# A change to a kernel

A Trainium2 kernel in raw Bass for eight cores. Each change is traced through the code before it is run; then its result is given, and at the end why.

## The inputs

From the reference program:

~~~python
D_MODEL = 1024
BATCH = 8
SEQ = 2048
DEPTH = 4
N_MIXERS = 3
N_A_LAYERS = (DEPTH + 2) // 3
N_B_LAYERS = (DEPTH + 1) // 3
N_C_LAYERS = DEPTH // 3
A_CHUNK = 128
A_GROUPS = 8
A_WIDTH = 3 * D_MODEL
A_GROUP_DIM = A_WIDTH // A_GROUPS
B_WIDTH = D_MODEL
B_WINDOWS = (2, 4, 8, 16)
B_GROUPS = len(B_WINDOWS)
B_GROUP_DIM = B_WIDTH // B_GROUPS
C_WIDTH = D_MODEL
C_KERNEL = 31
MLP_HIDDEN = 4 * D_MODEL
EPS = 1e-6
kernel_name = "interleaved_gmlp_pool_conformer_trunk"
def setup_inputs(seed: int = 0) -> dict:
    key = jax.random.key(seed)
    ks = iter(jax.random.split(key, 32))
    def nrm(shape, scale):
        return jax.random.normal(next(ks), shape, jnp.float32) * scale
    def gain(shape, noise=0.05):
        return 1.0 + nrm(shape, noise)
    na, nb, nc = N_A_LAYERS, N_B_LAYERS, N_C_LAYERS
    return {
        "x": nrm((BATCH, SEQ, D_MODEL), 1.0),
        "norm_mix": gain((DEPTH, D_MODEL)),
        "norm_mlp": gain((DEPTH, D_MODEL)),
        "norm_final": gain((D_MODEL,)),
        "a_w_in": nrm((na, D_MODEL, 2 * A_WIDTH), D_MODEL ** -0.5),
        "a_b_in": nrm((na, 2 * A_WIDTH), 0.01),
        "a_vn_g": gain((na, A_WIDTH)),
        "a_vn_b": nrm((na, A_WIDTH), 0.01),
        "a_w_s": nrm((na, A_GROUPS, A_CHUNK, A_CHUNK), A_CHUNK ** -0.5),
        "a_b_s": gain((na, A_GROUPS, A_CHUNK), 0.1),
        "a_w_out": nrm((na, A_WIDTH, D_MODEL), A_WIDTH ** -0.5),
        "b_w_in": nrm((nb, D_MODEL, B_WIDTH), D_MODEL ** -0.5),
        "b_w_grp": nrm((nb, B_GROUPS, B_GROUP_DIM, B_GROUP_DIM), B_GROUP_DIM ** -0.5),
        "b_b_grp": nrm((nb, B_GROUPS, B_GROUP_DIM), 0.01),
        "b_scale": gain((nb, B_WIDTH), 0.1),
        "b_w_out": nrm((nb, B_WIDTH, D_MODEL), B_WIDTH ** -0.5),
        "c_w_in": nrm((nc, D_MODEL, 2 * C_WIDTH), D_MODEL ** -0.5),
        "c_w_dw": nrm((nc, C_KERNEL, C_WIDTH), C_KERNEL ** -0.5),
        "c_b_dw": nrm((nc, C_WIDTH), 0.01),
        "c_ln_g": gain((nc, C_WIDTH)),
        "c_ln_b": nrm((nc, C_WIDTH), 0.01),
        "c_w_out": nrm((nc, C_WIDTH, D_MODEL), C_WIDTH ** -0.5),
        "m_w1": nrm((DEPTH, D_MODEL, MLP_HIDDEN), D_MODEL ** -0.5),
        "m_w2": nrm((DEPTH, MLP_HIDDEN, D_MODEL), MLP_HIDDEN ** -0.5),
    }
~~~

## The kernel

This version passes the check below. Parts that the changes do not touch are left out, as marked.

~~~python
import numpy as np
from contextlib import ExitStack
import concourse.bass as bass
import concourse.mybir as mybir
from concourse.bass_utils import run_bass_kernel_spmd
F32 = mybir.dt.float32
BF16 = mybir.dt.bfloat16
AF = mybir.ActivationFunctionType
ALU = mybir.AluOpType
D = 1024
KC = 8
AW = 3072
# ... lines 13 to 80 left out
def build_blocks(inp):
    f = {n: np.asarray(inp[n], dtype=np.float32) for n in DENSE}
    out = {n: rows(f[n]) for n in ("a_w_in", "b_w_in", "b_w_out", "c_w_in", "c_w_out", "m_w1")}
    out["m_w2"] = f["m_w2"].reshape(4, 8, 4, 128, D).transpose(0, 1, 3, 2, 4).reshape(4, 8, 128, 4096)
# ... lines 85 to 107 left out
class Engine:
# ... lines 109 to 112 left out
    def wait_ge(self, key):
        if key is None or self.marks.silent:
            return
        sem, n = self.marks.at[key]
        if self.seen.get(sem, 0) < n:
            self.seen[sem] = n
            self.e.wait_ge(self.marks.sems[sem], n)
class Ring:
# ... lines 121 to 127 left out
    def take(self, use, among=None):
        slot = next(s for s in self.order if among is None or s in among)
        self.order.remove(slot)
        self.order.append(slot)
        old, self.held[slot] = self.held[slot], use
# ... lines 133 to 143 stand in the diff
    dram = {}
    def din(name, shape):
        dram[name] = nc.dram_tensor(name, list(shape), F32, kind="ExternalInput").ap()
# ... lines 147 to 159 left out
    din("m_w1", (4, 8, 128, 4096))
    din("m_w2", (4, 8, 128, 4096))
    out_d = nc.dram_tensor("out", [D, S], F32, kind="ExternalOutput").ap()
    def sb(name, shape, dt, stack=es):
        return stack.enter_context(nc.sbuf_tensor(name, list(shape), dt))
    sem_names = ["x_in%d" % i for i in range(10)] + ["pv_in", "consts", "invc", "banks", "stat_mm", "squares", "presum", "log", "inv_root",
                 "inv", "h", "mh", "relu", "hidden", "x_sum", "brow", "v_bias", "masked", "wmb", "gain_bias", "gelu_v", "v_stat",
                 "aggr", "v_root", "v_inv", "v_norm", "gelu_u", "gate", "gated", "bsp", "halo", "p", "sums", "pooled", "grp",
                 "sig", "glu", "yT", "clear", "spread", "spread_p", "toep0", "toep1", "conv", "conv2", "acc", "mean", "var", "cinv", "cent", "z", "scaled"]
# ... lines 169 to 174 left out
    xT = sb("xT", (128, KC, S), F32)
    pv = sb("pv", (128, NPCOL), F32)
    ident = sb("ident", (128, 128), F32)
    onesf = sb("onesf", (128, 128), F32)
    cmask = sb("cmask", (128, 128), F32)
    invc = sb("invc", (128, 16), F32)
    onesm = sb("onesm", (128, 128), BF16)
    epst = sb("epst", (128, 1), F32)
    ring = [sb(f"ring{i}", (128, SLOT_ELEMS), BF16) for i in range(NSLOT)]
    sqb = [sb(f"rsq{i}", (128, 512), BF16) for i in range(NSQ)]
    sqsum = sb("sqsum", (128, 512), F32)
    sdb = [sb(f"rsd{i}", (128, 512), F32) for i in range(2)]
    hTp = [sb(f"hTp{i}", (128, KC, 512), BF16) for i in range(2)]
# ... lines 188 to 197 stand in the diff
        a_v = sb("a_v", (128, 4, AW), BF16, ph)
        a_wmb = sb("a_wmb", (128, 8, 128), BF16, ph)
        a_brow = sb("a_brow", (128, AW), BF16, ph)
        a_uT = sb("a_uT", (128, ACJ, 512), BF16, ph)
        a_gt = [sb(f"a_gt{i}", (128, 512), F32, ph) for i in range(2)]
        a_stats = sb("a_stats", (128, 4, 6, 6), F32, ph)
        a_mv = sb("a_mv", (128, 4, 2), F32, ph)
        a_sdv = sb("a_sdv", (128, 4), F32, ph)
        a_nmr = sb("a_nmr", (128, 4), F32, ph)
    uTf = a_uT[:].rearrange("p a b -> p (a b)")
    def f32_view(lo):
        return uTf[:, lo * 512:(lo + 4) * 512].bitcast(F32).rearrange("p (g t) -> p g t", g=8)
    a_wst, a_wmf, a_bsb = f32_view(0), f32_view(4), f32_view(8)
    a_bvr = uTf[0:1, 12 * 512:18 * 512]
    with ExitStack() as ph:
        b_pext = [sb(f"b_pext{i}", (128, KC, 528), F32, ph) for i in range(2)]
        b_tA = sb("b_tA", (128, KC, 528), F32, ph)
        b_tB = sb("b_tB", (128, 6, 528), F32, ph)
        b_pooled = sb("b_pooled", (128, KC, 512), BF16, ph)
        b_bsp = sb("b_bsp", (128, 8), F32, ph)
        b_fx = sb("b_fx", (128, 2, 16), F32, ph)
    with ExitStack() as ph:
        c_reg = sb("c_reg", (128, 32768), BF16, ph)
        c_y = sb("c_y", (128, 2, 512), BF16, ph)
        c_sg = [sb(f"c_sg{i}", (128, 512), F32, ph) for i in range(2)]
        c_rs1 = sb("c_rs1", (128, 512), F32, ph)
# ... lines 224 to 230 left out
    c_cT = [h[:].rearrange("p a b -> p (a b)").bitcast(F32) for h in hTp]
# ... lines 232 to 235 left out
    def slot(r, use):
        return r.of.get(use, 0) if mark.silent else r.of[use]
    def bank(use):
        return banks[slot(bank_ring, use)]
    def w_slot(use, a):
        s = ring[slot(w_ring, use)]
        return s[:].rearrange("p (a b) -> p a b", a=a)
    def c_acc(dc, tt):
        return c_low[:, tt, dc, :] if tt < 2 else c_up[:, dc, tt - 2, :]
    def mlp_free(l):
        return {0: ("s", l, 3, 23), 1: ("pooled", 3, 0), 2: ("cent", 1, 7)}[l % 3]
# ... lines 247 to 253 stand in the diff
            pe.wait_ge(("drained", old))
        return banks[i]
    def pe_stat(pe, k):
        bk = pe_take(pe, ("stat", k))
        for kc in range(KC):
            pe.wait_ge(("sq", k, kc))
            keys = [("sq_taken", k, kc)] + ([("stat", k)] if kc == 7 else [])
            pe.e.matmul(bk[:], lhsT=onesm[:], rhs=sqb[slot(sq_ring, (k, kc))][:], start=(kc == 0), stop=(kc == 7)).then_inc(*up("stat_mm", *keys))
    def pe_stat_sum(pe, k):
        bk = pe_take(pe, ("stat", k))
# ... lines 264 to 304 stand in the diff
    def pe_mixer_a(pe, l):
        def bias_rows():
            for vp in range(6):
                bk = pe_take(pe, ("bv", l, vp))
                pe.wait_ge(("bvr", l))
                pe.e.matmul(bk[:], lhsT=onesm[0:1, :], rhs=a_bvr[:, vp * 512:(vp + 1) * 512], start=True, stop=True).then_inc(*up("banks", ("bv", l, vp)))
        def v_part(tt):
            for vp in range(6):
                if tt == 0 and vp == 3:
                    for half in range(2):
                        bk = pe_take(pe, ("tr", l, half))
                        pe.wait_ge(("consts",))
                        pe.wait_ge(("wst", l))
                        for j in range(4):
                            tr = pe.e.transpose(out=bk[:, j * 128:(j + 1) * 128], in_=a_wst[:, half * 4 + j, :], identity=ident[:])
                        tr.then_inc(*up("banks", ("tr", l, half)))
                if tt == 0 and vp == 5:
                    for half in range(2):
                        bk = pe_take(pe, ("rs", l, half))
                        pe.wait_ge(("wmf", l, 1))
                        pe.e.matmul(bk[:], lhsT=onesf[:], rhs=a_wmf[:, half * 4:half * 4 + 4, :], start=True, stop=True).then_inc(
                            *up("banks", ("rs", l, half)))
                for c in range(4):
                    bk = pe_take(pe, ("v", l, tt, vp, c))
                    pe.wait_ge(("w", "wv", l, tt, vp))
                    pe.wait_ge(("h", l, tt, 7))
                    w = w_slot(("wv", l, tt, vp), 8)
                    for kc in range(KC):
                        mm = pe.e.matmul(bk[:], lhsT=hTp[tt % 2][:, kc, c * 128:(c + 1) * 128], rhs=w[:, kc, :], start=(kc == 0), stop=(kc == 7))
                    keys = [("v", l, tt, vp, c)] + ([("w_used", ("wv", l, tt, vp))] if c == 3 else [])
                    mm.then_inc(*up("banks", *keys))
        def u_group(tt, cj):
            bk = pe_take(pe, ("u", l, tt, cj))
            pe.wait_ge(("w", "wu", l, tt, cj // 4))
            pe.wait_ge(("h", l, tt, 7))
            w = w_slot(("wu", l, tt, cj // 4), 8)
            for kc in range(KC):
                mm = pe.e.matmul(bk[:], lhsT=w[:, kc, cj % 4 * 128:(cj % 4 + 1) * 128], rhs=hTp[tt % 2][:, kc, :], start=(kc == 0), stop=(kc == 7))
            keys = [("u", l, tt, cj)] + ([("w_used", ("wu", l, tt, cj // 4))] if cj % 4 == 3 else [])
            mm.then_inc(*up("banks", *keys))
        def s_group(tt, cj):
            bk = pe_take(pe, ("s", l, tt, cj))
            pe.wait_ge(("wmb", l))
            pe.wait_ge(("vn", l, tt, 3))
            for c in range(4):
                mm = pe.e.matmul(bk[:, c * 128:(c + 1) * 128], lhsT=a_v[:, c, cj * 128:(cj + 1) * 128], rhs=a_wmb[:, cj // 3, :], start=True, stop=True)
            mm.then_inc(*up("banks", ("s", l, tt, cj)))
        def o_part(tt):
            for dc in range(KC):
                bk = pe_take(pe, ("o", l, tt, dc))
                pe.wait_ge(("w", "wo", l, tt, dc // 2, 0))
                pe.wait_ge(("w", "wo", l, tt, dc // 2, 1))
                ws = [w_slot(("wo", l, tt, dc // 2, h), 16) for h in range(2)]
                for cj in range(ACJ):
                    pe.wait_ge(("gu", l, tt, cj))
                    mm = pe.e.matmul(bk[:], lhsT=ws[cj // 12][:, cj % 12, dc % 2 * 128:(dc % 2 + 1) * 128], rhs=a_uT[:, cj, :],
                                     start=(cj == 0), stop=(cj == 23))
                keys = [("o", l, tt, dc)] + ([("w_used", ("wo", l, tt, dc // 2, h)) for h in range(2)] if dc % 2 else [])
                mm.then_inc(*up("banks", *keys))
                if dc == 4 and tt + 2 < NT and (l == 0 or tt):
                    pe_stat_sum(pe, ("n", l, tt + 2))
                if tt == 3 and dc in (4, 7):
                    pe_stat_sum(pe, ("m", l, dc // 7))
# ... lines 368 to 371 left out
        if l == 3:
            pe_stat_sum(pe, ("n", l, 2))
        for tt in range(NT):
            lag = 2 if tt else 8
            for cj in range(ACJ):
                u_group(tt, cj)
                if l == 0 and tt == 0 and cj == 19:
                    pe_stat_sum(pe, ("n", l, 1))
# ... lines 380 to 386 left out
    def pe_mixer_b(pe, l):
        def p_part(tt):
            for dc in range(KC):
                bk = pe_take(pe, ("p", tt, dc))
                pe.wait_ge(("w", "bi", tt, dc // 4))
                pe.wait_ge(("h", l, tt, 7))
                w = w_slot(("bi", tt, dc // 4), 8)
                for kc in range(KC):
                    mm = pe.e.matmul(bk[:], lhsT=w[:, kc, dc % 4 * 128:(dc % 4 + 1) * 128], rhs=hTp[tt % 2][:, kc, :], start=(kc == 0), stop=(kc == 7))
                keys = [("p", tt, dc)] + ([("w_used", ("bi", tt, dc // 4))] if dc % 4 == 3 else [])
                mm.then_inc(*up("banks", *keys))
                if (tt, dc) == (0, 4):
                    pe_stat_sum(pe, ("n", l, 2))
                if (tt, dc) == (1, 7):
                    pe_stat_sum(pe, ("n", l, 3))
        def g_part(tt):
            wg = w_slot(("bg", tt), 16)
            for g in (3, 2, 1, 0):
                for ec in range(2):
                    bk = pe_take(pe, ("g", tt, g, ec))
                    pe.wait_ge(("w", "bg", tt))
                    pe.wait_ge(("pooled", tt, g))
                    for kk in range(2):
                        mm = pe.e.matmul(bk[:], lhsT=wg[:, g * 2 + kk, ec * 128:(ec + 1) * 128], rhs=b_pooled[:, 2 * g + kk, :], start=(kk == 0), stop=(kk == 1))
                    keys = [("g", tt, g, ec)] + ([("w_used", ("bg", tt))] if (g, ec) == (0, 1) else [])
                    mm.then_inc(*up("banks", *keys))
        def o_part(tt, h):
            for dc in range(4 * h, 4 * h + 4):
                bk = pe_take(pe, ("bo", tt, dc))
                pe.wait_ge(("w", "bo", tt, h))
                pe.wait_ge(("y2", tt, 0))
                w = w_slot(("bo", tt, h), 8)
                for kc in range(KC):
                    mm = pe.e.matmul(bk[:], lhsT=w[:, kc, dc % 4 * 128:(dc % 4 + 1) * 128], rhs=hTp[tt % 2][:, kc, :], start=(kc == 0), stop=(kc == 7))
                keys = [("bo", tt, dc)] + ([("w_used", ("bo", tt, h))] if dc % 4 == 3 else [])
                mm.then_inc(*up("banks", *keys))
# ... lines 423 to 427 left out
        for tt in range(NT):
# ... lines 429 to 431 left out
            if tt == 2:
                pe_stat_sum(pe, ("m", l, 0))
            o_part(tt, 1)
        pe_stat_sum(pe, ("m", l, 1))
    LOW, HIGH = (0, 1, 2, 3), (4, 5, 6, 7)
    def pe_mixer_c(pe, l):
        def glu(tt):
            for dc in range(KC):
                if tt < 2 and dc == 6:
                    pe_stat_sum(pe, ("n", l, tt + 2))
                for n in ("ca", "cg"):
                    bk = pe_take(pe, (n, tt, dc))
                    pe.wait_ge(("w", n, dc // 4))
                    pe.wait_ge(("h", l, tt, 7))
                    w = w_slot((n, dc // 4), 8)
                    for kc in range(KC):
                        mm = pe.e.matmul(bk[:], lhsT=w[:, kc, dc % 4 * 128:(dc % 4 + 1) * 128], rhs=hTp[tt % 2][:, kc, :], start=(kc == 0), stop=(kc == 7))
                    mm.then_inc(*up("banks", (n, tt, dc)))
        def conv(dc):
# ... lines 451 to 454 left out
            for j in range(4):
                bk = pe_take(pe, ("cv", dc, j), LOW)
                for c in range(8):
                    w0, w1 = (w_slot((n, dc % 2), 32)[:, j * 8 + c, :] for n in ("ca", "cg"))
                    pe.e.matmul(bk[:, c * 64:(c + 1) * 64], lhsT=w0, rhs=y[:, :, j * 8 + c], start=True, stop=False)
                    mm = pe.e.matmul(bk[:, c * 64 + 1:(c + 1) * 64], lhsT=w1, rhs=y[:, 0:63, j * 8 + c], start=False, stop=True)
                keys = [("w_used", (n, dc % 2)) for n in ("ca", "cg")] if j == 3 and dc > 5 else []
                mm.then_inc(*up("banks", ("cv", dc, j), *keys))
        def stat(bm, bq, tt, dc):
            for bk, n in ((bm, "cm"), (bq, "cq")):
                pe.wait_ge(("sq", (n, tt), dc))
                keys = [("sq_taken", (n, tt), dc)] + ([(n, tt)] if dc == 7 else [])
                pe.e.matmul(bk[:], lhsT=onesm[:], rhs=sqb[slot(sq_ring, ((n, tt), dc))][:], start=(dc == 0), stop=(dc == 7)).then_inc(
                    *up("stat_mm", *keys))
        def back01(tt):
            bm, bq = pe_take(pe, ("cm", tt + 2)), pe_take(pe, ("cq", tt + 2))
            bks = [pe_take(pe, ("co", tt, dc)) for dc in range(6)]
            for kc in range(KC):
                stat(bm, bq, tt + 2, kc)
                pe.wait_ge(("z", tt, kc))
                for dc in range(6):
                    pe.wait_ge(("w", "co", dc // 4))
                    w = w_slot(("co", dc // 4), 8)
                    mm = pe.e.matmul(bks[dc][:], lhsT=w[:, kc, dc % 4 * 128:(dc % 4 + 1) * 128], rhs=hTp[tt][:, kc, :], start=(kc == 0), stop=(kc == 7))
                    if kc == 7:
                        mm.then_inc(*up("banks", ("co", tt, dc)))
            back(tt, 6)
        def back(tt, first=0):
            for dc in range(first, KC):
                bk = pe_take(pe, ("co", tt, dc))
                pe.wait_ge(("z", tt, 7))
                w = w_slot(("co", dc // 4), 8)
                for kc in range(KC):
                    mm = pe.e.matmul(bk[:], lhsT=w[:, kc, dc % 4 * 128:(dc % 4 + 1) * 128], rhs=hTp[tt % 2][:, kc, :], start=(kc == 0), stop=(kc == 7))
                keys = [("co", tt, dc)] + ([("w_used", ("co", dc // 4))] if tt == 3 and dc % 4 == 3 else [])
                mm.then_inc(*up("banks", *keys))
# ... lines 491 to 495 left out
        for dc in range(KC + 2):
            if dc < KC:
                conv(dc)
            if dc > 1:
                for tt in range(2):
                    stat(*held[tt], tt, dc - 2)
        back01(0)
        back01(1)
        pe_w1(pe, l, 0)
        pe_stat_sum(pe, ("m", l, 0))
        back(2)
        pe_w1(pe, l, 1)
        pe_stat_sum(pe, ("m", l, 1))
        back(3)
    def pe_program(e):
        pe = Engine(e, mark)
        pe.wait_ge(("consts",))
        for l in range(4):
            (pe_mixer_a, pe_mixer_b, pe_mixer_c)[l % 3](pe, l)
            pe_mlp(pe, l)
    def act_squares(act, k, tt, v):
        for kc in range(KC):
            i, old = sq_ring.take((k, kc))
            if old is not None:
                act.wait_ge(("sq_taken", *old))
            act.wait_ge(("x", kc, tt, v))
            act.e.activation(out=sqb[i][:], in_=xs(kc, tt), func=AF.Square).then_inc(*up("squares", ("sq", k, kc)))
# ... lines 523 to 529 left out
    def act_norm_inv(act, k):
        i, old = sd_ring.take(k)
        act_inv(act, k, sdb[i][:], ("sd_used", old) if old is not None else None)
    def act_norm(act, k, tt, v):
        act_squares(act, k, tt, v)
        act_norm_inv(act, k)
    def act_prep_squares(act, l, tt):
        act_squares(act, ("m", l, tt), tt, xv(l))
# ... lines 538 to 567 stand in the diff
        def v_part(tt):
            for vp in range(6):
                if tt == 0 and vp == 3:
                    act.wait_ge(("wmf", l, 1))
# ... lines 572 to 586 left out
        if l == 0:
            act_norm(act, ("n", l, 0), 0, 0)
# ... lines 589 to 595 left out
        if l == 3:
            act_norm_inv(act, ("n", l, 2))
        for tt in range(NT):
            for cj in range(ACJ):
                u_group(tt, cj)
                if l == 0 and tt == 0 and cj == 10:
                    act_squares(act, ("n", l, 1), 1, 0)
                if l == 0 and tt == 0 and cj == 19:
                    act_norm_inv(act, ("n", l, 1))
            if tt + 1 < NT:
# ... lines 606 to 612 stand in the diff
        act_prep_inv(act, l, 0)
        act_prep_inv(act, l, 1)
    def act_mixer_b(act, l):
        bs = PCOLS["b_scale"]
        def p_part(tt):
            for dc in range(KC):
# ... lines 619 to 623 left out
                if (tt, dc) == (0, 5):
                    act_norm_inv(act, ("n", l, 2))
        def y_part(tt):
            for g in (3, 2, 1, 0):
                for ec in range(2):
                    oc = 2 * g + ec
                    act.wait_ge(("g", tt, g, ec))
                    act.wait_ge(("bsp",))
                    act.wait_ge(("bo", tt - 2, 7) if tt > 1 else ("p", tt + 2, 7))
                    keys = [("y2", tt, g)] if ec else []
# ... lines 634 to 640 stand in the diff
        y_part(0)
        p_part(3)
        y_part(1)
        y_part(2)
        act_prep_squares(act, l, 0)
        y_part(3)
        act_prep_inv(act, l, 0)
        act_prep_squares(act, l, 1)
        act_prep_inv(act, l, 1)
    def act_mixer_c(act, l):
        bd, lg, lb = PCOLS["c_bdw"], PCOLS["c_lng"], PCOLS["c_lnb"]
        def glu(tt):
            for dc in range(KC):
# ... lines 654 to 660 stand in the diff
                    *up("sig", ("sig", tt, dc), ("drained", ("cg", tt, dc))))
        def evict(dc):
            for j in (0, 1):
# ... lines 664 to 675 left out
        def moments(tt):
            act.wait_ge(("cm", tt))
            act.wait_ge(("cent", tt - 2, 7) if tt > 1 else ("sd_used", ("n", l, 3)))
# ... lines 679 to 687 left out
        def ln_chunk(tt, dc):
            act.wait_ge(("nr", tt, dc))
            act.wait_ge(("co", tt - 2, 7) if tt > 1 else ("acc", 7))
            act.e.activation(out=hTp[tt % 2][:, dc, :], in_=c_nr[dc % 2][:], func=AF.Silu, bias=pv[:, lb + dc:lb + dc + 1], scale=pv[:, lg + dc:lg + dc + 1]).then_inc(
# ... lines 692 to 696 left out
        for dc in range(KC):
# ... lines 698 to 701 left out
        for tt in range(2):
# ... lines 703 to 706 left out
        for tt in range(2):
# ... lines 708 to 713 left out
        for dc in range(KC):
            ln_chunk(2, dc)
            if dc == 1:
                act_prep_squares(act, l, 0)
        act_prep_inv(act, l, 0)
        for dc in range(KC):
            ln_chunk(3, dc)
            if dc == 1:
                act_prep_squares(act, l, 1)
            if dc == 3:
                act_w1(act, l, 0)
        act_prep_inv(act, l, 1)
        act_w1(act, l, 1)
    def act_program(e):
        act = Engine(e, mark)
        act.wait_ge(("consts",))
        for l in range(4):
            (act_mixer_a, act_mixer_b, act_mixer_c)[l % 3](act, l)
            act_mlp(act, l)
    def dve_norm(dve, k, l, tt, v, dst, free):
        sd = sdb[slot(sd_ring, k)]
        g = PCOLS[f"norm_mix{l}"]
        dve.wait_ge(("inv", k))
        dve.wait_ge(("pv",))
        dve.wait_ge(free)
        for kc in range(KC):
            dve.wait_ge(("x", kc, tt, v))
            keys = [("h", l, tt, kc)] + ([("sd_used", k)] if kc == 7 else [])
            dve.e.scalar_tensor_tensor(out=dst[:, kc, :], in0=xs(kc, tt), scalar=pv[:, g + kc:g + kc + 1], in1=sd[:], op0=ALU.mult, op1=ALU.mult).then_inc(
                *up("h", *keys))
    def dve_add(dve, use, dc, tt, v):
        dve.wait_ge(use)
        dve.wait_ge(("x", dc, tt, v - 1))
        dve.e.tensor_tensor(out=xs(dc, tt), in0=bank(use)[:], in1=xs(dc, tt), op=ALU.add).then_inc(
            *up("x_sum", ("x", dc, tt, v), ("drained", use)))
# ... lines 749 to 762 stand in the diff
    def dve_prep(dve, l, tt):
        g = PCOLS[f"norm_mlp{l}"]
        dve.wait_ge(mlp_free(l) if tt < 2 else None)
        dve.wait_ge(("x", 7, tt, xv(l)))
        for kc in range(KC):
# ... lines 768 to 795 stand in the diff
        ia = l // 3
        vg, vb = PCOLS[f"a_vng{ia}"], PCOLS[f"a_vnb{ia}"]
        def v_part(tt):
            for vp in range(6):
# ... lines 800 to 816 left out
                for c in range(4):
                    bk = bank(("v", l, tt, vp, c))
                    dve.wait_ge(("v", l, tt, vp, c))
                    dve.wait_ge(("brow", l, vp))
                    dve.e.tensor_tensor(out=bk[:], in0=bk[:], in1=a_brow[:, vp * 512:(vp + 1) * 512], op=ALU.add).then_inc(*up("v_bias", ("vb", l, tt, vp, c)))
# ... lines 822 to 841 left out
        def s_group(tt, cj):
# ... lines 843 to 845 left out
            dve.e.scalar_tensor_tensor(out=gt[:].rearrange("p (a b) -> p a b", a=4), in0=bank(("s", l, tt, cj))[:].rearrange("p (a b) -> p a b", a=4),
                                       scalar=pv[:, vg + cj:vg + cj + 1], in1=a_S[:, cj:cj + 1, :].broadcast_to([128, 4, 128]), op0=ALU.mult, op1=ALU.add).then_inc(
                *up("gate", ("gate", l, tt, cj), ("drained", ("s", l, tt, cj))))
# ... lines 849 to 855 stand in the diff
        v_norm(0)
        for tt in range(NT):
            for cj in range(ACJ):
                s_group(tt, cj)
                if l == 0 and tt == 0 and cj == 14:
                    dve_norm(dve, ("n", l, 1), l, 1, v0, hTp[1], None)
# ... lines 862 to 864 left out
            if tt == 3:
                dve.wait_ge(("gate", l, 3, 23))
                dve_prep(dve, l, 0)
                dve_prep(dve, l, 1)
            for dc in range(KC):
                dve_add(dve, ("o", l, tt, dc), dc, tt, xv(l))
                if tt + 2 < NT and dc == 4:
# ... lines 872 to 878 stand in the diff
        def piece(tt, i):
            p, W = b_pext[tt % 2], 528
            if i == 0:
# ... lines 882 to 918 left out
        dve_norm(dve, ("n", l, 2), l, 2, v0, hTp[0], ("p", 0, 7))
        for i in range(8):
            piece(0, i)
        dve_norm(dve, ("n", l, 3), l, 3, v0, hTp[1], ("p", 1, 7))
        for i in range(8):
            piece(1, i)
        for tt in range(NT):
            for i in range(8):
                if tt + 2 < NT:
                    piece(tt + 2, i)
                dve_add(dve, ("bo", tt, i), i, tt, xv(l))
            if tt in (1, 2):
# ... lines 931 to 937 stand in the diff
            dve.wait_ge(("yT", tt, dc - 2) if dc > 1 else ("yT", tt - 1, dc + 6) if tt else None)
            dve.e.tensor_tensor(out=c_y[:, dc % 2, :], in0=bank(("ca", tt, dc))[:], in1=c_sg[dc % 2][:], op=ALU.mult).then_inc(
                *up("glu", ("glu", tt, dc), ("drained", ("ca", tt, dc))))
            dve.wait_ge(("glu", tt, dc))
            dve.e.transpose(out=c_yT[dc][:, tt * 16:(tt + 1) * 16, :].rearrange("p b c -> p (b c)"), in_=c_y[:, dc % 2, :]).then_inc(*up("yT", ("yT", tt, dc)))
        def clear(i):
            dve.wait_ge(("cg", 3, 3 + 4 * i))
            for n in ("ca", "cg"):
                dve.e.memset(w_slot((n, i), 32).rearrange("p a b -> p (a b)").bitcast(F32), 0.0).then_inc(*up("clear", ("clear", n, i)))
        def spread(dc, q):
            lo, hi = 32 * q, 32 * q + 32
            for part, n in enumerate(("ca", "cg")):
# ... lines 950 to 952 left out
                src = w_slot(("toep", dc), 4)[lo:hi, 2 * (dc % 2) + part, :].rearrange("p (c t) -> p c t", t=32)
                keys = [("spread", dc, q)] if part else []
                dve.e.tensor_copy(out=w_slot((n, dc % 2), 32)[lo:hi, :, lo:hi], in_=src).then_inc(*up("spread", *keys))
# ... lines 956 to 965 left out
        def ln_head(tt):
# ... lines 967 to 970 left out
            dve.e.tensor_tensor(out=tmp[:], in0=c_mean[tt % 2][:], in1=c_mean[tt % 2][:], op=ALU.mult).then_inc(*up("var", ("mm", tt)))
            dve.wait_ge(("mm", tt))
            dve.e.tensor_tensor(out=rs, in0=rs, in1=tmp[:], op=ALU.subtract).then_inc(*up("var", ("var", tt)))
        def ln_chunk(tt, dc):
# ... lines 975 to 979 left out
            dve.e.scalar_tensor_tensor(out=nr[:], in0=c_acc(dc, tt), scalar=pv[:, bd + dc:bd + dc + 1], in1=c_mean[tt % 2][:],
                                       op0=ALU.add, op1=ALU.subtract).then_inc(*up("cent", ("cent", tt, dc)))
            dve.wait_ge(("cent", tt, dc))
            dve.wait_ge(("cinv", tt))
            dve.e.tensor_tensor(out=nr[:], in0=nr[:], in1=c_rs[tt % 2], op=ALU.mult).then_inc(*up("cent", ("nr", tt, dc)))
        def back(tt):
            for dc in range(KC):
                dve_add(dve, ("co", tt, dc), dc, tt, xv(l))
        dve.wait_ge(before(l, False))
        for tt in range(NT):
# ... lines 990 to 996 left out
            if tt < 2:
                dve_norm(dve, ("n", l, tt + 2), l, tt + 2, v0, hTp[tt], ("cg", tt, 7))
# ... lines 999 to 1001 left out
        for dc in range(KC):
# ... lines 1003 to 1006 left out
        for tt in range(NT):
            if tt in (0, 2):
                ln_head(tt)
                ln_head(tt + 1)
            for dc in range(KC):
                ln_chunk(tt, dc)
                if tt == 3 and dc == 3:
                    dve_w1(dve, l, 0)
                if tt and dc == (3 if tt == 3 else 1):
                    back(tt - 1)
            if tt == 1:
                dve_prep(dve, l, 0)
            if tt == 2:
                dve_prep(dve, l, 1)
        dve_w1(dve, l, 1)
        back(3)
    def dve_program(e):
        dve = Engine(e, mark)
        for l in range(4):
            (dve_mixer_a, dve_mixer_b, dve_mixer_c)[l % 3](dve, l)
            dve_mlp(dve, l)
    def load(pool, use, src):
        i, old = w_ring.take(use)
        if old is not None:
            pool.wait_ge(("w_used", old))
        pool.e.dma_start(out=ring[i][:, 0:src.shape[-1]], in_=src, max_dma_last_dim=8192).then_inc(*up("w_in%d" % i, ("w", *use), by=16))
    def sum_squares(pool, k):
        for kc in range(1, KC):
            s = sqb[slot(sq_ring, (k, kc))]
            pool.wait_ge(("sq", k, kc))
            if kc == 1:
                pool.wait_ge(last_sum[0])
            else:
                pool.wait_ge(("part", k, kc - 1))
            keys = [("sq_taken", k, kc), ("part", k, kc)] if kc < 7 else [("sum", k)]
            if kc == 1:
                keys.append(("sq_taken", k, 0))
            pool.e.tensor_tensor(out=s[:] if kc == 7 else sqsum[:], in0=sqb[slot(sq_ring, (k, 0))][:] if kc == 1 else sqsum[:], in1=s[:], op=ALU.add).then_inc(
# ... lines 1045 to 1063 stand in the diff
    def pool_mixer_a(pool, l):
        ia = l // 3
        w_in, w_out = dram["a_w_in"][ia], dram["a_w_out"][ia]
        def v_part(tt):
            for vp in range(6):
                load(pool, ("wv", l, tt, vp), w_in[6 + vp])
                if tt == 0 and l == 3 and vp in (0, 1, 3):
                    sum_squares(pool, ("n", l, (vp + 1) // 2))
                if (l, tt, vp) == (0, 1, 1):
                    sum_squares(pool, ("n", l, 1))
        if l == 3:
            pool.wait_ge(before(2, True))
        pool.e.dma_start(out=a_bvr, in_=dram["a_b_in"][ia:ia + 1, AW:2 * AW], max_dma_last_dim=8192).then_inc(*up("bv_in%d" % ia, ("bvr", l), by=16))
# ... lines 1077 to 1080 left out
        for tt in range(NT):
            for q in range(6):
                load(pool, ("wu", l, tt, q), w_in[q])
            if tt + 1 < NT:
                v_part(tt + 1)
            for dp in range(4):
                for h in range(2):
                    load(pool, ("wo", l, tt, dp, h), w_out[dp, h])
                    if (dp, h) == (3, 0) and tt < 2 and (l == 0 or tt):
                        sum_squares(pool, ("n", l, tt + 2))
                    if (dp, h) == (3, 0) and tt == 3:
                        sum_squares(pool, ("m", l, 0))
    def pool_mixer_b(pool, l):
        def p_part(tt):
            for h in range(2):
                load(pool, ("bi", tt, h), dram["b_w_in"][0, h])
                if 2 * tt + h in (0, 1, 3, 5):
                    sum_squares(pool, ("n", l, {0: 0, 1: 1, 3: 2, 5: 3}[2 * tt + h]))
        def o_part(tt, h):
            load(pool, ("bo", tt, h), dram["b_w_out"][0, h])
        def g_part(tt):
            load(pool, ("bg", tt), dram["b_w_grp"][0])
# ... lines 1103 to 1107 left out
        for tt in range(NT):
            o_part(tt, 0)
            if tt == 3:
                sum_squares(pool, ("m", l, 0))
# ... lines 1112 to 1114 left out
    def pool_mixer_c(pool, l):
        for h in range(2):
            for n, o in (("ca", 0), ("cg", D)):
                load(pool, (n, h), dram["c_w_in"][0, o // 512 + h])
                if (n, h) != ("ca", 1):
                    sum_squares(pool, ("n", l, {("ca", 0): 0, ("cg", 0): 1, ("cg", 1): 2}[n, h]))
        i, old = w_ring.take(("toep", 0))
        pool.wait_ge(("w_used", old))
        for dc in range(KC):
            w_ring.of[("toep", dc)] = i
        def toep(dc):
            pool.wait_ge(("spread", dc - 2, 1) if dc > 1 else None)
            pool.wait_ge(("spread", dc - 2, 3) if dc > 1 else None)
            pool.e.dma_start(out=ring[i][:, dc % 2 * 2048:(dc % 2 + 1) * 2048], in_=dram["toep"][:, dc, :], max_dma_last_dim=8192).then_inc(
                *up("toep%d" % (dc % 2), ("toep", dc), by=16))
        def spread(dc, q):
            lo, hi = 32 * q, 32 * q + 32
            for part, n in enumerate(("ca", "cg")):
# ... lines 1133 to 1135 left out
                src = w_slot(("toep", dc), 4)[lo:hi, 2 * (dc % 2) + part, :].rearrange("p (c t) -> p c t", t=32)
                keys = ([("spread", dc, q)] + ([("w_used", ("toep", 0))] if dc == 7 else [])) if part else []
                if q == 0:
                    keys = keys[:1]
                pool.e.tensor_copy(out=w_slot((n, dc % 2), 32)[lo:hi, :, lo:hi], in_=src).then_inc(*up("spread_p", *keys))
        toep(0)
        toep(1)
        sum_squares(pool, ("n", l, 3))
        for dc in range(KC):
# ... lines 1145 to 1148 left out
        for h in range(2):
            load(pool, ("co", h), dram["c_w_out"][0, h])
# ... lines 1151 to 1165 left out
    def sp_program(e):
        sp = Engine(e, mark)
        def load_x(tt, after):
            sp.wait_ge(after)
            n = 1 if tt else 2
            for h in range(2 * n):
                k = 4 // n
                sp.e.dma_start(out=xT[:, h * k:h * k + k, tt * 512:(tt + 1) * 512],
                               in_=dram["x"][h * k * 128:(h + 1) * k * 128, tt * 512:(tt + 1) * 512].rearrange("(kc p) s -> p kc s", p=128)).then_inc(
                    *up("x_in%d" % (tt * 2 + 2 + h if tt else h), *[("x", h * k + j, tt, 0) for j in range(k)], by=16))
        def spatial(l):
            ia = l // 3
            sp.wait_ge(before(2, True) if l else ("inv", ("n", 0, 0)))
            sp.e.dma_start(out=a_wst, in_=dram["a_w_s"][ia].rearrange("g t s -> t g s")).then_inc(*up("ws_in%d" % ia, ("wst", l), by=16))
            sp.e.dma_start(out=a_bsb.rearrange("p g t -> p (g t)"), in_=dram["a_b_s"][ia].partition_broadcast(128)).then_inc(
                *up("bs_in%d" % ia, ("bsb", l), by=16))
        load_x(0, None)
        sp.e.dma_start(out=pv[:], in_=dram["pvec"]).then_inc(*up("pv_in", ("pv",), by=16))
# ... lines 1184 to 1188 left out
        for tt in range(NT):
# ... lines 1190 to 1193 left out
        for tt in range(NT):
# ... lines 1195 to 1227 left out
~~~

## The check

Each version is built for the chip and then run in the instruction-level simulator with its race detector on. The run must end, and the outputs must be finite and agree with the reference within bounds. A version can fail by a data race, a semaphore race, a deadlock, NaN or inf, wrong values, a read of memory that it has not written, or a refusal by the build. The simulator fills memory that was never written with NaN and refuses most reads of bytes that still belong to an earlier tile.

## Change 1, to the kernel above

~~~diff
--- before.py
+++ after.py
@@ -133,11 +133,11 @@
         self.of[use] = slot
         return slot, old
 NT = 4
-UNITS = [(2 * q + e, 2 * p + j) for q in range(4) for p in range(2) for e in range(2) for j in range(2)]
+UNITS = [(q, tt) for q in range(4) for tt in range(4)]
 S = 512 * NT
 PHASES = ("a0", "m0", "b1", "m1", "c2", "m2", "a3", "m3")
-def xv(l, fb=None):
-    return 9 * l + (1 if fb is None else 2 + fb)
+def xv(l, q=None):
+    return 5 * l + (1 if q is None else 2 + q)
 def build_program():
     nc = bass.Bass("TRN2", target_bir_lowering=False)
     es = ExitStack()
@@ -188,10 +188,11 @@
     banks = [es.enter_context(nc.psum_tensor(f"bank{i}", [128, 512], F32)) for i in range(8)]
     with ExitStack() as ph:
         m_rs01 = sb("m_rs01", (128, 2, 512), F32, ph)
-        m_aT = [sb(f"m_aT{i}", (128, 4, 512), BF16, ph) for i in range(2)]
+        m_aT0 = sb("m_aT0", (128, 8, 512), BF16, ph)
         m_rl = [sb(f"m_rl{i}", (128, 512), F32, ph) for i in range(2)]
         h_all = [sb(f"m_hT{i}", (128, KC, 512), BF16, ph) for i in range(2)] + hTp
         m_rs23 = sb("m_rs23", (128, 2, 512), F32, ph)
+        m_aT = [m_aT0, sb("m_aT1", (128, 8, 512), BF16, ph)]
     m_rstd = [m_rs01[:, 0, :], m_rs01[:, 1, :], m_rs23[:, 0, :], m_rs23[:, 1, :]]
     with ExitStack() as ph:
         a_S = sb("a_S", (128, ACJ, 128), F32, ph)
@@ -247,7 +248,7 @@
     def before(l, mlp):
         if mlp:
             return ("x", 7, 3, xv(l))
-        return ("x", 7, 3, xv(l - 1, 7)) if l else None
+        return ("x", 7, 3, xv(l - 1, 3)) if l else None
     def pe_take(pe, use, among=None):
         i, old = bank_ring.take(use, among)
         if old is not None:
@@ -264,41 +265,42 @@
         pe.wait_ge(("sum", k))
         pe.e.matmul(bk[:], lhsT=onesm[:], rhs=sqb[slot(sq_ring, (k, 7))][:], start=True, stop=True).then_inc(*up("stat_mm", ("sq_taken", k, 7), ("stat", k)))
     def pe_w1(pe, l, i):
-        fb, tt = UNITS[i]
-        for fc in range(4):
+        q, tt = UNITS[i]
+        for fc in range(8):
+            use = ("w1", l, 2 * q + fc // 4)
             bk = pe_take(pe, ("w1", l, i, fc))
-            pe.wait_ge(("w", "w1", l, fb))
+            pe.wait_ge(("w", *use))
             pe.wait_ge(("mh", l, tt, 7))
-            w = w_slot(("w1", l, fb), 8)
+            w = w_slot(use, 8)
             for kc in range(KC):
-                mm = pe.e.matmul(bk[:], lhsT=w[:, kc, fc * 128:(fc + 1) * 128], rhs=h_all[tt][:, kc, :],
+                mm = pe.e.matmul(bk[:], lhsT=w[:, kc, fc % 4 * 128:(fc % 4 + 1) * 128], rhs=h_all[tt][:, kc, :],
                                  start=(kc == 0), stop=(kc == 7))
-            keys = [("w1", l, i, fc)] + ([("w_used", ("w1", l, fb))] if tt == 3 and fc == 3 else [])
+            keys = [("w1", l, i, fc)] + ([("w_used", use)] if tt == 3 and fc % 4 == 3 else [])
             mm.then_inc(*up("banks", *keys))
     def pe_w2(pe, l, i):
-        fb, tt = UNITS[i]
+        q, tt = UNITS[i]
         for dc in range(KC):
             bk = pe_take(pe, ("w2", l, i, dc))
-            pe.wait_ge(("w", "w2", l, fb))
-            pe.wait_ge(("aT", l, i, 3))
-            w = w_slot(("w2", l, fb), 4)
-            for fc in range(4):
-                mm = pe.e.matmul(bk[:], lhsT=w[:, fc, dc * 128:(dc + 1) * 128], rhs=m_aT[i % 2][:, fc, :],
-                                 start=(fc == 0), stop=(fc == 3))
-            keys = [("w2", l, i, dc)] + ([("w_used", ("w2", l, fb))] if tt == 3 and dc == 7 else [])
+            for fc in range(8):
+                use = ("w2", l, 2 * q + fc // 4)
+                pe.wait_ge(("w", *use))
+                pe.wait_ge(("aT", l, i, fc))
+                mm = pe.e.matmul(bk[:], lhsT=w_slot(use, 4)[:, fc % 4, dc * 128:(dc + 1) * 128], rhs=m_aT[i % 2][:, fc, :],
+                                 start=(fc == 0), stop=(fc == 7))
+            keys = [("w2", l, i, dc)] + ([("w_used", ("w2", l, 2 * q + h)) for h in range(2)] if tt == 3 and dc == 7 else [])
             mm.then_inc(*up("banks", *keys))
     def pe_mlp(pe, l):
         first = 2 if l == 2 else 0
         if first == 0:
             pe_w1(pe, l, 0)
-        for i in range(32):
-            if first <= i + 1 < 32:
+        for i in range(16):
+            if first <= i + 1 < 16:
                 pe_w1(pe, l, i + 1)
-            if i in (2, 3):
-                pe_stat_sum(pe, ("m", l, i))
-            if i in (29, 31):
-                pe_stat_sum(pe, ("n", l + 1, (i - 29) // 2) if l < 3 else ("f", 3, (i - 29) // 2))
+            if i in (13, 15):
+                pe_stat_sum(pe, ("n", l + 1, (i - 13) // 2) if l < 3 else ("f", 3, (i - 13) // 2))
             pe_w2(pe, l, i)
+            if i in (0, 1):
+                pe_stat_sum(pe, ("m", l, i + 2))
         if l == 3:
             pe_stat(pe, ("f", 3, 2))
             pe_stat(pe, ("f", 3, 3))
@@ -538,30 +540,32 @@
     def act_prep_inv(act, l, tt):
         act_inv(act, ("m", l, tt), m_rstd[tt], mlp_free(l) if tt < 2 else ("cent", 3, 7) if l == 2 else None)
     def act_w1(act, l, i):
-        for fc in range(4):
+        for fc in range(8):
             act.wait_ge(("rl", l, i, fc))
-            act.wait_ge(("w2", l, i - 2, 7) if i > 1 else None)
+            act.wait_ge(("w2", l, i - 2, 7) if i > 1 else ("cent", 3, 7) if l == 2 and i == 1 else None)
             act.e.activation(out=m_aT[i % 2][:, fc, :], in_=m_rl[fc % 2][:], func=AF.Square).then_inc(*up("hidden", ("aT", l, i, fc)))
     def act_mlp(act, l):
         first = 2 if l == 2 else 0
         if first == 0:
             act_w1(act, l, 0)
-        for i in range(32):
-            if first <= i + 1 < 32:
+        for i in range(16):
+            if i == 0:
+                act_prep_squares(act, l, 2)
+            if first <= i + 1 < 16:
                 act_w1(act, l, i + 1)
-            if i in (2, 3):
-                act_prep_inv(act, l, i)
-            if i in (1, 2):
-                act_prep_squares(act, l, i + 1)
-            if i in (29, 31):
-                act_norm_inv(act, ("n", l + 1, (i - 29) // 2) if l < 3 else ("f", 3, (i - 29) // 2))
-            if i in (28, 29):
-                act_squares(act, ("n", l + 1, i - 28) if l < 3 else ("f", 3, i - 28), i - 28, xv(l, 7))
+            if i == 0:
+                act_prep_squares(act, l, 3)
+            if i in (0, 1):
+                act_prep_inv(act, l, i + 2)
+            if i in (13, 15):
+                act_norm_inv(act, ("n", l + 1, (i - 13) // 2) if l < 3 else ("f", 3, (i - 13) // 2))
+            if i in (12, 13):
+                act_squares(act, ("n", l + 1, i - 12) if l < 3 else ("f", 3, i - 12), i - 12, xv(l, 3))
         if l < 3:
-            act_squares(act, ("n", l + 1, 2), 2, xv(l, 7))
+            act_squares(act, ("n", l + 1, 2), 2, xv(l, 3))
         else:
-            act_norm(act, ("f", 3, 2), 2, xv(3, 7))
-            act_norm(act, ("f", 3, 3), 3, xv(3, 7))
+            act_norm(act, ("f", 3, 2), 2, xv(3, 3))
+            act_norm(act, ("f", 3, 3), 3, xv(3, 3))
     def act_mixer_a(act, l):
         ia = l // 3
         bu = PCOLS[f"a_bu{ia}"]
@@ -606,7 +610,7 @@
                 v_part(tt + 1)
                 v_root(tt + 1)
             if tt + 2 < NT and (l == 0 or tt):
-                act_norm(act, ("n", l, tt + 2), tt + 2, 0 if l == 0 else xv(l - 1, 7))
+                act_norm(act, ("n", l, tt + 2), tt + 2, 0 if l == 0 else xv(l - 1, 3))
         act_prep_squares(act, l, 0)
         act_prep_squares(act, l, 1)
         act.wait_ge(("gate", l, 3, 23))
@@ -634,7 +638,7 @@
                     act.e.activation(out=hTp[tt % 2][:, oc, :], in_=bank(("g", tt, g, ec))[:], func=AF.Identity, bias=b_bsp[:, oc:oc + 1],
                                      scale=pv[:, bs + oc:bs + oc + 1]).then_inc(*up("grp", ("drained", ("g", tt, g, ec)), *keys))
         p_part(0)
-        act_squares(act, ("n", l, 3), 3, xv(l - 1, 7))
+        act_squares(act, ("n", l, 3), 3, xv(l - 1, 3))
         p_part(1)
         act_norm_inv(act, ("n", l, 3))
         p_part(2)
@@ -654,7 +658,7 @@
                 if tt < 2 and dc == 7:
                     act_norm_inv(act, ("n", l, tt + 2))
                     if tt == 0:
-                        act_squares(act, ("n", l, 3), 3, xv(l - 1, 7))
+                        act_squares(act, ("n", l, 3), 3, xv(l - 1, 3))
                 act.wait_ge(("cg", tt, dc))
                 act.wait_ge(("glu", tt, dc - 2) if dc > 1 else ("glu", tt - 1, dc + 6) if tt else before(l, False))
                 act.e.activation(out=c_sg[dc % 2][:], in_=bank(("cg", tt, dc))[:], func=AF.Sigmoid).then_inc(
@@ -749,14 +753,14 @@
     def dve_after(dve, l, tt):
         if l < 3:
             if tt < 2:
-                dve_norm(dve, ("n", l + 1, tt), l + 1, tt, xv(l, 7), hTp[tt], ("w1", l, 30 + tt, 3))
+                dve_norm(dve, ("n", l + 1, tt), l + 1, tt, xv(l, 3), hTp[tt], ("w1", l, 14 + tt, 7))
             return
         k = ("f", 3, tt)
         sd = sdb[slot(sd_ring, k)]
         g = PCOLS["norm_final"]
         dve.wait_ge(("inv", k))
         for kc in range(KC):
-            dve.wait_ge(("x", kc, tt, xv(3, 7)))
+            dve.wait_ge(("x", kc, tt, xv(3, 3)))
             keys = [("y", kc, tt)] + ([("sd_used", k)] if kc == 7 else [])
             dve.e.scalar_tensor_tensor(out=xs(kc, tt), in0=xs(kc, tt), scalar=pv[:, g + kc:g + kc + 1], in1=sd[:], op0=ALU.mult, op1=ALU.mult).then_inc(
                 *up("scaled", *keys))
@@ -768,28 +772,29 @@
             dve.e.tensor_scalar(out=h_all[tt][:, kc, :], in0=xs(kc, tt), scalar1=pv[:, g + kc:g + kc + 1], scalar2=None, op0=ALU.mult).then_inc(
                 *up("mh", ("mh", l, tt, kc)))
     def dve_w1(dve, l, i):
-        fb, tt = UNITS[i]
-        for fc in range(4):
+        q, tt = UNITS[i]
+        for fc in range(8):
             dve.wait_ge(("w1", l, i, fc))
             dve.wait_ge(("inv", ("m", l, tt)))
-            dve.wait_ge(("aT", l, i, fc - 2) if fc > 1 else ("aT", l, i - 1, fc + 2) if i else mlp_free(l))
+            dve.wait_ge(("aT", l, i, fc - 2) if fc > 1 else ("aT", l, i - 1, fc + 6) if i else mlp_free(l))
             dve.e.scalar_tensor_tensor(out=m_rl[fc % 2][:], in0=bank(("w1", l, i, fc))[:], scalar=0.0, in1=m_rstd[tt], op0=ALU.max, op1=ALU.mult).then_inc(
                 *up("relu", ("rl", l, i, fc), ("drained", ("w1", l, i, fc))))
     def dve_mlp(dve, l):
         first = 2 if l == 2 else 0
         if first == 0:
             dve_w1(dve, l, 0)
-        for i in range(32):
-            fb, tt = UNITS[i]
-            if first <= i + 1 < 32:
+        for i in range(16):
+            q, tt = UNITS[i]
+            if i == 0:
+                dve_prep(dve, l, 2)
+            if first <= i + 1 < 16:
                 dve_w1(dve, l, i + 1)
-            if i in (1, 2):
-                dve_prep(dve, l, i + 1)
-            if i == 30:
-                dve_after(dve, l, 0)
+            if i == 0:
+                dve_prep(dve, l, 3)
+            if i in (14, 15):
+                dve_after(dve, l, i - 14)
             for dc in range(KC):
-                dve_add(dve, ("w2", l, i, dc), dc, tt, xv(l, fb))
-        dve_after(dve, l, 1)
+                dve_add(dve, ("w2", l, i, dc), dc, tt, xv(l, q))
         dve_after(dve, l, 2)
         dve_after(dve, l, 3)
     def dve_mixer_a(dve, l):
@@ -849,7 +854,7 @@
             dve.wait_ge(("gate", l, tt, cj))
             dve.wait_ge(("gelu", l, tt, cj))
             dve.e.tensor_tensor(out=a_uT[:, cj, :], in0=gt[:], in1=a_uT[:, cj, :], op=ALU.mult).then_inc(*up("gated", ("gu", l, tt, cj)))
-        v0 = 0 if l == 0 else xv(l - 1, 7)
+        v0 = 0 if l == 0 else xv(l - 1, 3)
         if l == 0:
             dve_norm(dve, ("n", l, 0), l, 0, v0, hTp[0], None)
         v_part(0)
@@ -872,7 +877,7 @@
                     dve_norm(dve, ("n", l, tt + 2), l, tt + 2, v0, hTp[tt % 2], ("u", l, tt, 23))
     def dve_mixer_b(dve, l):
         bg, bs = PCOLS["b_bgrp"], PCOLS["b_scale"]
-        v0 = xv(l - 1, 7)
+        v0 = xv(l - 1, 3)
         def halo(tt):
             dve.wait_ge(("pext", tt - 1, 7))
             dve.e.tensor_copy(out=b_pext[tt % 2][:, :, 0:16], in_=b_pext[(tt - 1) % 2][:, :, 512:528]).then_inc(*up("halo", ("halo", tt)))
@@ -931,7 +936,7 @@
                 dve_prep(dve, l, tt - 1)
     def dve_mixer_c(dve, l):
         bd = PCOLS["c_bdw"]
-        v0 = xv(l - 1, 7)
+        v0 = xv(l - 1, 3)
         def glu(tt, dc):
             dve.wait_ge(("ca", tt, dc))
             dve.wait_ge(("sig", tt, dc))
@@ -1045,19 +1050,21 @@
                 *up("presum", *keys))
         last_sum[0] = ("sum", k)
     def pool_mlp(pool, l):
-        for fb in range(8):
-            load(pool, ("w1", l, fb), dram["m_w1"][l, fb])
-            if fb == 0 and l % 3 == 0:
-                sum_squares(pool, ("m", l, 1))
-            if fb == 1 and l == 1:
-                sum_squares(pool, ("m", l, 1))
-            if fb == 1 and l == 2:
-                sum_squares(pool, ("m", l, 0))
-                sum_squares(pool, ("m", l, 1))
-            if fb == 2:
-                sum_squares(pool, ("m", l, 2))
-                sum_squares(pool, ("m", l, 3))
-            load(pool, ("w2", l, fb), dram["m_w2"][l, fb])
+        for q in range(4):
+            for h in range(2):
+                load(pool, ("w1", l, 2 * q + h), dram["m_w1"][l, 2 * q + h])
+                if (q, h) == (0, 0) and l % 3 == 0:
+                    sum_squares(pool, ("m", l, 1))
+                if (q, h) == (0, 1) and l == 1:
+                    sum_squares(pool, ("m", l, 1))
+                if (q, h) == (0, 1) and l == 2:
+                    sum_squares(pool, ("m", l, 0))
+                    sum_squares(pool, ("m", l, 1))
+                if (q, h) == (1, 0):
+                    sum_squares(pool, ("m", l, 2))
+                    sum_squares(pool, ("m", l, 3))
+            for h in range(2):
+                load(pool, ("w2", l, 2 * q + h), dram["m_w2"][l, 2 * q + h])
         if l == 3:
             sum_squares(pool, ("f", 3, 0))
             sum_squares(pool, ("f", 3, 1))
~~~

### Trace

1. Hunks in order.
 - `UNITS` shrinks from 32 to 16 entries `(q, tt)`; `xv` strides by 5 per layer.
 - `m_aT` becomes two (128, 8, 512) BF16 tiles, the second placed after `m_rs23`.
 - `before` uses `xv(l - 1, 3)`.
 - `pe_w1` takes 8 banks per unit and reads two weight slots. `pe_w2` accumulates 8 chunks. `pe_mlp` runs 16 units and moves the ("m", l, 2/3) statistics after `pe_w2`.
 - `act_w1`, `act_mlp`, `dve_w1` and `dve_mlp` follow, with 8 chunks and moved squares, inverse and prep calls.
 - `dve_after` waits on ("w1", l, 14 + tt, 7). Several `xv(…, 7)` become `xv(…, 3)`.
 - `pool_mlp` loads w1, w1, w2, w2 per q.
 - `pe_mixer_c`, which calls `pe_w1` itself, has no hunk.

2. Versions of x. Layer l has its mixer sum at 5l+1 and its MLP sums at 5l+2 to 5l+5, and the next mixer sum is 5(l+1)+1 = 5l+6. `dve_add` waits on v−1: for q=0 that is 5l+1 = `xv(l)`, and for the mixer of layer l+1 it is 5l+5 = `xv(l, 3)`. The chain has no gap, and each unit adds once per (q, tt). Closed.

3. Where do the new `m_aT` bytes lie? From the phase base: `m_rs01` 0–4 KiB, `m_aT0` 4–12 (the room of the old pair), `m_rl` 12–16, two `m_hT` 16–32, `m_rs23` 32–36, `m_aT1` 36–44.
 - In phase A, `a_S` is 24·128·4 = 12 KiB, `a_v` 24 KiB, `a_wmb` 2 KiB, `a_brow` 6 KiB, so `a_uT` starts at exactly 44 KiB. The new tile lies over `a_wmb` and `a_brow`. The last PE read of `a_wmb` is ("s", l, 3, 23), which is `mlp_free`. DVE waits on it before ("rl", l, 0, 0), and ACT writes the tile only after rl. `a_brow` is read earlier by DVE. Closed.
 - In phase B it lies over `b_tA` (33–49.5 KiB). `mlp_free` is ("pooled", 3, 0); the pooling lines are left out, so whether that is the last read of `b_tA` is not visible.
 - In phase C, `c_reg` is 64 KiB. The definitions of `c_low` and `c_up` are left out; if they are its halves, the tile is in the upper half, whose last centring read is ("cent", 3, 7), the wait added for l == 2, i == 1. Growth by 8 KiB stays below the 64 KiB of `c_reg`, so space does not change.

4. MLP of layers 0, 1 and 3: does the bank use still turn over? `pe_w1(0)` needs inv(m, 0), whose statistic is issued in the mixer (`pe_mixer_a` at dc 4; `pe_mixer_b` at tt == 2), before `pe_w1`.
 - i = 0: `pe_w1(1)`, `pe_w2(0)`, then stat ("m", l, 2). Unit 2 is issued at i = 1, after that statistic. Good: ("inv", ("m", l, 2)) can arrive before its eight banks must drain.
 - i = 1: w1(2), w2(1), stat m3; w1(3) at i = 2. Good.
 - i = 13: `pe_w1(14)` fills all eight banks, then stat (n, l+1, 0) takes the bank of ("w1", l, 14, 0). DVE drains it in `dve_w1(14)`, which needs inv(m, 2), long available. Closed.
 - i = 15: the bank taken by stat (n, l+1, 1) needs drains DVE has made by `dve_w1(15)` or by the adds of unit 14; `dve_after(0)` before those adds waits on inv (n, 0), whose statistic was at i = 13. Closed.

5. Pool order: are the sums for m2 behind a load that needs units later than 2? They follow the load of w1 block 2, the fifth load of the MLP. NSLOT is left out, but mixer C holds ca0, cg0, ca1, cg1 and toep together, so there are at least five slots. With five, block 2 replaces the last load of the mixer, freed before unit 2. No cycle.

6. hTp at the layer's end: unit 14 is tt = 2 and reads `h_all[2]` = `hTp[0]`; unit 15 reads `hTp[1]`. `dve_after` waits on w1(14+tt, 7), the last reader of each. Closed.

7. Layer 2: `pe_mixer_c` issues, after `back01(1)`, `pe_w1(pe, l, 0)`, then `pe_stat_sum(pe, ("m", l, 0))`, then `back(2)`. How many banks does the first now take? `Ring.take` gives the first slot of `order` and moves it to the end (`self.order.remove(slot)`, `self.order.append(slot)`). `banks` has eight tensors.
 - `back01(1)` takes cm 3, cq 3, co(1,0..5), then co(1,6) and co(1,7): the last eight uses are co(1,0..7), one per bank.
 - `pe_w1(2, 0)` now runs `for fc in range(8)`: fc 0 to 7 replace co(1,0) to co(1,7). DVE drains those in `back(1)` during tt = 2, so all eight matmul groups can issue. The eight banks then hold ("w1", 2, 0, 0..7).
 - `pe_stat_sum` begins with `bk = pe_take(pe, ("stat", k))`: the oldest slot is that of ("w1", 2, 0, 0), so PE executes `pe.wait_ge(("drained", old))` on it.

8. Who signals ("drained", ("w1", 2, 0, 0))? Only `dve_w1(2, 0)`, in its `*up("relu", ("rl", l, i, fc), ("drained", ("w1", l, i, fc)))`. Before that instruction stands `dve.wait_ge(("inv", ("m", l, tt)))` with tt = 0. The relu result is multiplied by `m_rstd[0]`, so the wait is real.
 - inv ("m", 2, 0) comes from ACT: `act_prep_inv(act, l, 0)` calls `act_inv` for k = ("m", 2, 0). The body of `act_inv` is left out; its name, and the bank filled by `pe_stat_sum` that carries key ("stat", k), make it the reader of that statistic.
 - ("stat", ("m", 2, 0)) is signalled only by the matmul that follows the blocked `pe_take`.

9. Does an escape exist? Another order of the ring would need `among`, but `pe_stat_sum` passes none. A ninth bank does not exist: PSUM has 8 banks of 2 KiB per partition, as the Trainium skill's PSUM page states, and each `[128, 512]` F32 bank fills one. The PE queue issues its waits in program order, so the statistic cannot pass its own wait. In the earlier version four chunks were taken, so the statistic got the bank of co(1,4), drained by `back(1)`; the doubling to eight closes the loop. ACT also stops in `act_prep_inv(l, 0)` before `ln_chunk(3, ·)`.

10. The same shape returns for unit 1: `pe_w1(pe, l, 1)` is followed by stat ("m", l, 1), again with eight fresh w1 banks waiting on inv ("m", 2, 1). It would block too if the first were passed.

11. Weighing: layers 0 and 1 show no certain fault in the printed lines; the `b_tA` overlay in step 3 is only unverified. In layer 2 PE waits for a drain, DVE for an inverse, ACT for a statistic that PE has not issued. It holds on every schedule. The forecast is a hang in layer 2's mixer.

Verdict before the run: it deadlocks (chance of passing: 4 in 100).

### Result

The version deadlocked.

~~~text
DeadlockException: Deadlock detected!
simulate(): machine quiescent with 5 timeline(s) still parked — deadlock:
  Core 0: DVE waits for ACT, ACT waits for PE, PE waits for DVE.
  Core 0: DVE is stuck at I-7982 (EventSemaphore, just before kernel.py:985): z (Sem160) is 24 and must be >= 25. ACT I-3287 (Activation, kernel.py:695) would add 1, but comes 6 instructions after I-3281, where ACT is stuck; 7 more instructions would add to it.
  Core 0: ACT is stuck at I-3281 (EventSemaphore, just before kernel.py:528): stat_mm (Sem114) is 91 and must be >= 92. PE I-21122 (Matmult, kernel.py:266) would add 1, but comes 2 instructions after I-21120, where PE is stuck; 29 more instructions would add to it.
  Core 0: PE is stuck at I-21120 (EventSemaphore, just before kernel.py:266): relu (Sem122) is 256 and must be >= 257. DVE I-7992 (TensorScalarPtr, kernel.py:780) would add 1, but comes 10 instructions after I-7982, where DVE is stuck; 255 more instructions would add to it.
  Core 0: PL is stuck at I-880 (EventSemaphore, just before kernel.py:1049): squares (Sem115) is 232 and must be >= 234. ACT I-3292 (Activation, kernel.py:524) would add 1, but comes 11 instructions after I-3281, where ACT is stuck; 119 more instructions would add to it.
  Core 0: SP is stuck at I-63 (EventSemaphore, just before kernel.py:1186): x_sum (Sem124) is 336 and must be >= 352. DVE I-8014 (TensorTensor, kernel.py:751) would add 1, but comes 32 instructions after I-7982, where DVE is stuck; 303 more instructions would add to it.
~~~

## Trying a fix

Steps 7 and 8 found this loop. PE parks before line 266, stat ("m", 2, 0), needing relu 257 (256 from two layers of 16 by 8); ACT lacks stat_mm 92, so DVE lacks z 25. Step 10 has the twin. Each statistic must take its bank before its eight w1 groups.

~~~diff
--- before.py
+++ after.py
@@ -504,9 +504,9 @@
         back01(0)
         back01(1)
+        pe_stat_sum(pe, ("m", l, 0))
         pe_w1(pe, l, 0)
-        pe_stat_sum(pe, ("m", l, 0))
         back(2)
+        pe_stat_sum(pe, ("m", l, 1))
         pe_w1(pe, l, 1)
-        pe_stat_sum(pe, ("m", l, 1))
         back(3)
     def pe_program(e):
~~~

The statistics now take the banks of co(1,0) and co(2,0), which DVE drains without that unit's inverse. Chunk 7 of each w1 unit reuses the statistic's bank, likely drained by `act_inv`, which runs before the ReLUs. Pool's sums need only squares of finished sums and two w1 loads into slots likely free. The remaining risk is a later race over `m_aT1` at 36 to 44 KiB; writes of `a_brow` and `a_wmb` in layer 3 likely follow PE's matmuls. Chance of passing: 82 in 100.

The patched version passed the check.

The run confirms the two swaps together; neither was tested alone, and the patched version was not run on a chip. The patch cures the fault and keeps all eight-chunk units. In layer 2, PE's w1 groups of units 0 and 1 now wait behind their statistics. "need only squares" is false: `sum_squares` also has `pool.wait_ge(last_sum[0])`. `act_inv`, the slots and the layer 3 writes were guesses at left-out lines.

## Why change 1 failed

The rule comes from the code: each engine executes its waits in program order, over eight banks, so a statistic may not take a bank whose drain depends on that statistic. Before the change, four chunks per unit left an older bank for it, one that `back(1)` drains for unit 0 and `back(2)` for unit 1. These are real waits, so a chip would hang too (not run).

The trace in hindsight. The trace's forecast was right, and steps 7 and 8 decided it.

Step 11's "DVE for an inverse" is false: DVE stands earlier, at the wait for z, behind ACT, and the inverse wait is never reached. Step 9 already had ACT stopped before `ln_chunk(3, ·)`.

Step 10's second block was never run: the patched version swaps both pairs at once, so no run shows unit 1's block alone. The code supports it.

Step 3's `b_tA` and `c_low`/`c_up` doubts and step 5's NSLOT rested on left-out lines. The patched version keeps that layout and load order and passes in the simulator, which settles nothing for a chip. Step 8's `act_inv` was a guess the message supports.

To carry over. When a change makes a matmul unit take more PSUM banks, recount every caller: find which bank each later matmul on the same queue will now take, and check that the drain of that bank does not need that matmul. A unit that fills the whole ring hands the next matmul its own oldest bank.
